# A change to a kernel

A Trainium2 kernel in Tile. Each change is traced through the code before it is run; then its result is given, and at the end why.

## The inputs

From the reference program:

~~~python
D_MODEL = 2048
BATCH = 1
SEQ = 512
DEPTH = 1
MLA_HEADS = 8
MLA_Q_RANK = 512
MLA_KV_RANK = 256
MLA_NOPE_DIM = 128
MLA_ROPE_DIM = 64
MLA_QK_DIM = MLA_NOPE_DIM + MLA_ROPE_DIM
MLA_V_DIM = 128
MLA_WIDTH = MLA_HEADS * MLA_V_DIM
ROPE_THETA = 10000.0
Q_BLOCK = 128
NEG_INF = -1e30
GLA_HEADS = 4
GLA_VALUE_DIM = D_MODEL // 2
GLA_KEY_DIM = GLA_VALUE_DIM // 2
GLA_HEAD_K = GLA_KEY_DIM // GLA_HEADS
GLA_HEAD_V = GLA_VALUE_DIM // GLA_HEADS
GLA_GATE_RANK = 16
GLA_GATE_TAU = 16.0
GLA_CHUNK = 64
MIX_WIDTH = MLA_WIDTH + GLA_VALUE_DIM
IN_SPLITS = (MLA_Q_RANK, MLA_KV_RANK, MLA_ROPE_DIM,
             GLA_KEY_DIM, GLA_KEY_DIM, GLA_VALUE_DIM, GLA_GATE_RANK, GLA_VALUE_DIM)
IN_COLS = sum(IN_SPLITS)
D_FF = -(-8 * D_MODEL // (3 * 256)) * 256
N_MOD = 6
RMS_EPS = 1e-6
kernel_name = "hybrid_mla_gla_sandwich_adaln_block"
_drawn_inputs = setup_inputs
def setup_inputs(seed: int = 0) -> dict:
    key = jax.random.key(seed)
    ks = jax.random.split(key, 24)
    f32 = jnp.float32
    L = DEPTH
    def nrm(k, shape, scale):
        return jax.random.normal(k, shape, f32) * scale
    def gain(k, shape):
        return 1.0 + 0.02 * jax.random.normal(k, shape, f32)
    offsets = jax.random.randint(ks[2], (BATCH, 1), 0, 4096, dtype=jnp.int32)
    positions = offsets + jnp.arange(SEQ, dtype=jnp.int32)[None, :]
    return {
        'x': nrm(ks[0], (BATCH, SEQ, D_MODEL), 1.0),
        'c': nrm(ks[1], (BATCH, D_MODEL), 1.0),
        'positions': positions,
        'w_ada': nrm(ks[3], (L, D_MODEL, N_MOD * D_MODEL), D_MODEL ** -0.5),
        'b_ada': nrm(ks[4], (L, N_MOD * D_MODEL), 0.01),
        'g_pre_mix': gain(ks[5], (L, D_MODEL)),
        'g_post_mix': gain(ks[6], (L, D_MODEL)),
        'w_in': nrm(ks[7], (L, D_MODEL, IN_COLS), D_MODEL ** -0.5),
        'g_q': gain(ks[8], (L, MLA_Q_RANK)),
        'w_uq': nrm(ks[9], (L, MLA_Q_RANK, MLA_HEADS * MLA_QK_DIM), MLA_Q_RANK ** -0.5),
        'g_kv': gain(ks[10], (L, MLA_KV_RANK)),
        'w_uk': nrm(ks[11], (L, MLA_KV_RANK, MLA_HEADS * MLA_NOPE_DIM), MLA_KV_RANK ** -0.5),
        'w_uv': nrm(ks[12], (L, MLA_KV_RANK, MLA_HEADS * MLA_V_DIM), MLA_KV_RANK ** -0.5),
        'w_gate_up': nrm(ks[13], (L, GLA_GATE_RANK, GLA_KEY_DIM), GLA_GATE_RANK ** -0.5),
        'b_gate': nrm(ks[14], (L, GLA_KEY_DIM), 0.1),
        'g_gla': gain(ks[15], (L, GLA_HEAD_V)),
        'w_out': nrm(ks[16], (L, MIX_WIDTH, D_MODEL), MIX_WIDTH ** -0.5),
        'g_pre_ffn': gain(ks[17], (L, D_MODEL)),
        'g_post_ffn': gain(ks[18], (L, D_MODEL)),
        'w_ffn_gate': nrm(ks[19], (L, D_MODEL, D_FF), D_MODEL ** -0.5),
        'w_ffn_up': nrm(ks[20], (L, D_MODEL, D_FF), D_MODEL ** -0.5),
        'w_ffn_down': nrm(ks[21], (L, D_FF, D_MODEL), D_FF ** -0.5),
    }
def setup_inputs(seed=0):
    import zlib
    import numpy as np
    out = dict(_drawn_inputs(seed))
    spreads = {}
    factors = {'g_pre_mix': 3.062,
     'g_post_mix': 5.035,
     'g_q': 8.0,
     'g_kv': 8.0,
     'g_gla': 16.941,
     'g_pre_ffn': 13.057,
     'g_post_ffn': 21.781}
    for name, (base, spread) in spreads.items():
        noise = np.random.default_rng([zlib.crc32(name.encode()), seed]).standard_normal(out[name].shape)
        drawn = base * np.exp(spread * noise) if base else spread * noise
        out[name] = __import__('jax').numpy.asarray(drawn.astype(out[name].dtype))
    for name, factor in factors.items():
        out[name] = (out[name] * factor).astype(out[name].dtype)
    return out
~~~

## The kernel

This version passes the check below.

~~~python
import itertools
import math
from contextlib import ExitStack, contextmanager
import numpy as np
import concourse.bass as bass
import concourse.tile as tile
from concourse import mybir
from concourse._compat import with_exitstack
F32 = mybir.dt.float32
F32R = mybir.dt.float32r
I32 = mybir.dt.int32
AF = mybir.ActivationFunctionType
ALU = mybir.AluOpType
AX = mybir.AxisListType
PSUM = bass.MemoryType.PSUM
DRAM = bass.MemoryType.DRAM
P = 128
S = 512
D = 2048
KT = D // P
DFF = 5632
NFC = DFF // 512
NT = S // P
EPS = 1e-6
MAGIC = 12582912.0
N_T2 = 62
BUFS = {"pr": 3, "pT": 2}
ATT_SCALE = 192.0 ** -0.5
GLA_SCALE = 128.0 ** -0.5
INV2PI = []
_rest = 1.0 / (2.0 * math.pi)
for _ in range(4):
    _e = math.floor(math.log2(abs(_rest)))
    _q = 2.0 ** (_e - 11)
    _c = round(_rest / _q) * _q
    INV2PI.append(_c)
    _rest -= _c
C_BADA, C_GPRE, C_GPOST, C_GPREF, C_GPOSTF, C_GQ, C_GKV, C_GGLA = 0, 96, 112, 128, 144, 160, 164, 166
N_COLS = 168
K_ID, K_MASK, K_U, K_PQ, K_PD, K_DD, K_FREQ = 0, 128, 256, 384, 512, 640, 768
N_CST = 769
def shape_constants():
    cst = np.zeros((P, N_CST), np.float32)
    i = np.arange(P)
    row, col = i[:, None], i[None, :]
    cst[:, K_ID:K_ID + P] = row == col
    cst[:, K_MASK:K_MASK + P] = np.where(col <= row, 0.0, -1e30)
    cst[:, K_U:K_U + P] = np.where((row <= col) & (row // 64 == col // 64), 1.0 / 16.0, 0.0)
    cst[:, K_PQ:K_PQ + P] = row == (col ^ 32)
    cst[:, K_PD:K_PD + P] = (row - 64) == ((col % 64) ^ 32)
    cst[:, K_DD:K_DD + P] = (row - 64) == (col % 64)
    freq = np.array([1.0, 0.7498942017555237, 0.5623413324356079, 0.4216965138912201, 0.3162277638912201, 0.23713736236095428, 0.17782793939113617, 0.1333521455526352, 0.10000000149011612, 0.07498941570520401, 0.05623412877321243, 0.04216964915394783, 0.03162277862429619, 0.0237137358635664, 0.017782794311642647, 0.01333521492779255, 0.009999999776482582, 0.007498942315578461, 0.005623413249850273, 0.0042169648222625256, 0.003162277862429619, 0.0023713738191872835, 0.0017782794311642647, 0.0013335214462131262, 0.0010000000474974513, 0.0007498941849917173, 0.000562341301701963, 0.00042169648804701865, 0.0003162277862429619, 0.0002373713848291114, 0.00017782794020604342, 0.0001333521504420787], np.float32)
    cst[:, K_FREQ] = freq[i % 32]
    sel = np.zeros((P, 2, 4, P), np.float32)
    for b in range(4):
        hit = row == 32 * b + col % 32
        sel[:, 0, b] = hit
        sel[:, 1, b] = np.where(hit, np.where(col % 64 < 32, -1.0, 1.0), 0.0)
    return cst, sel.reshape(P, 1024)
@with_exitstack
def block_kernel(ctx, tc, xT, x, c, pos, w_ada, cols, w_g1, w_kqvr, w_uq, w_uk, w_uv, wg17,
                 w_out, w_fg, w_fu, w_fd, cst, sel, out):
    nc = tc.nc
    ep = ctx.enter_context
    cp = ep(tc.tile_pool(name="cp", bufs=1))
    sp = ep(tc.tile_pool(name="sp", bufs=N_T2))
    wp = ep(tc.tile_pool(name="wp", bufs=4))
    sm = ep(tc.tile_pool(name="sm", bufs=8))
    pp = ep(tc.tile_pool(name="pp", bufs=4, space=PSUM))
    dp = ep(tc.tile_pool(name="dp", bufs=1, space=DRAM))
    V, A, T = nc.vector, nc.scalar, nc.tensor
    dma = nc.sync.dma_start
    dma2 = nc.gpsimd.dma_start
    uid = [0]
    last_dve = [None]
    def nm(s):
        uid[0] += 1
        return f"{s}_{uid[0]}"
    @contextmanager
    def in_order():
        n0 = len(nc.cur_bb.bb.instructions)
        yield
        prev = None
        for i in nc.cur_bb.bb.instructions[n0:]:
            if i.engine == mybir.EngineType.PE:
                if prev is not None:
                    tc.add_manual_dep(i, prev.name, mybir.DependencyInfo(
                        mybir.DependencyClass.NoSync, mybir.DependencyReason.DATA), reason="in order")
                prev = i
    def t2(dt=F32, n=512):
        return sp.tile([P, n], dt, tag="t2k", name=nm("t"))
    def bank(g):
        return pp.tile([P, 512], F32, tag="ps" + g, name=nm("ps"), bufs=4)
    def small(n, tag, bufs=8):
        return sm.tile([P, n], F32, tag=tag, name=nm(tag), bufs=bufs)
    crow = [t2() for _ in range(4)]
    for n in range(4):
        dma(out=crow[n][0:1, :], in_=c[:, n * 512:(n + 1) * 512])
    cs = cp.tile([P, N_CST], F32, name="cs")
    dma(out=cs[:, :P], in_=cst[:, :P])
    pc = cp.tile([P, N_COLS], F32, name="pc")
    dma(out=pc, in_=cols)
    xn = []
    for k in range(KT):
        t = t2()
        dma(out=t, in_=xT[k])
        xn.append(t)
    cB = wp.tile([P, D], F32, tag="wr", name="cB")
    ones = cp.tile([P, P], F32, name="ones")
    V.memset(ones, 1.0)
    bias = cp.tile([P, 4], F32, name="bias")
    V.memset(bias[:, 0:1], math.pi / 2)
    V.memset(bias[:, 1:2], 1.0)
    halfpi_b, one_b = bias[:, 0:1], bias[:, 1:2]
    ident = cs[:, K_ID:K_ID + P]
    dmask = cs[:, K_MASK:K_MASK + P]
    U = cs[:, K_U:K_U + P]
    for n in range(4):
        A.activation(crow[n][0:1, :], crow[n][0:1, :], AF.Silu)
    for n in range(4):
        ps = bank("A")
        T.matmul(ps, lhsT=ones[0:1, :], rhs=crow[n][0:1, :], start=True, stop=True)
        V.tensor_copy(out=cB[:, n * 512:(n + 1) * 512], in_=ps)
    def rsqrt(src, n, w=1):
        v, y, b = small(w, "rv"), small(w, "ry"), small(w, "rb")
        V.tensor_scalar(v, src, 1.0 / n, EPS, op0=ALU.mult, op1=ALU.add)
        A.activation(y, v, AF.Sqrt)
        V.reciprocal(y, y)
        V.scalar_tensor_tensor(out=b, in0=v, scalar=-0.5, in1=y, op0=ALU.mult, op1=ALU.mult)
        V.tensor_tensor(out=b, in0=b, in1=y, op=ALU.mult)
        V.scalar_tensor_tensor(out=y, in0=b, scalar=1.5, in1=y, op0=ALU.add, op1=ALU.mult)
        return y
    def token_sums(sqs, n):
        ps = bank("B")
        for t in range(NT):
            for i, sq in enumerate(sqs):
                T.matmul(ps[:, t:t + 1], lhsT=sq[:, t * P:(t + 1) * P], rhs=ones[:, 0:1],
                         start=(i == 0), stop=(i == len(sqs) - 1))
        r = rsqrt(ps[:, 0:NT], n, NT)
        return diagonals([r[:, t:t + 1] for t in range(NT)])
    def diagonals(columns):
        dg = t2()
        for k, col in enumerate(columns):
            last_dve[0] = V.tensor_scalar(dg[:, k * P:(k + 1) * P], ident, col, None, op0=ALU.mult)
        return dg
    def spread(dg, row=None):
        ps = bank("B")
        row = t2() if row is None else row
        T.matmul(ps, lhsT=ones, rhs=dg, start=True, stop=True)
        A.copy(out=row, in_=ps)
        return row
    def token_rows(sqs, n):
        return spread(token_sums(sqs, n))
    def load_split(src, nkt, ncol):
        raw = wp.tile([P, 2048], F32, tag="wr", name=nm("wr"))
        dma(out=raw[:, :nkt * ncol], in_=src)
        per = 1024 // ncol if ncol <= 1024 else 1
        parts = []
        for k0 in range(0, nkt, per):
            n = min(per, nkt - k0) * ncol
            r = raw[:, k0 * ncol:k0 * ncol + n]
            hi = wp.tile([P, 1024], F32R, tag="wh", name=nm("hi"), bufs=8)
            lo = wp.tile([P, 1024], F32R, tag="wh", name=nm("lo"), bufs=8)
            A.copy(out=hi[:, :n], in_=r)
            V.tensor_tensor(out=lo[:, :n], in0=r, in1=hi[:, :n], op=ALU.subtract)
            for k in range(min(per, nkt - k0)):
                parts.append((hi[:, k * ncol:(k + 1) * ncol], lo[:, k * ncol:(k + 1) * ncol]))
        return parts
    def split(src, hi, lo):
        V.tensor_copy(out=hi, in_=src)
        V.tensor_tensor(out=lo, in0=src, in1=hi, op=ALU.subtract)
    def mm3(ps, lh, rh, start, stop):
        (a, b), (c_, d_) = lh, rh
        T.matmul(ps, lhsT=a, rhs=c_, start=start, stop=False)
        T.matmul(ps, lhsT=a, rhs=d_, start=False, stop=False)
        T.matmul(ps, lhsT=b, rhs=c_, start=False, stop=stop)
    def cut(pair, a, n):
        return pair[0][:, a:a + n], pair[1][:, a:a + n]
    adac = cp.tile([P, 96], F32, name="adac")
    def ada(j):
        raw = wp.tile([P, 2048], F32, tag="wr", name=nm("wr"))
        dma(out=raw, in_=w_ada[j])
        V.tensor_tensor_reduce(out=raw, in0=raw, in1=cB, scale=1.0, scalar=0.0,
                               op0=ALU.mult, op1=ALU.add, accum_out=adac[:, j:j + 1])
    b1 = cp.tile([P, 32], F32, name="b1")
    V.tensor_scalar(b1[:, 0:16], pc[:, 16:32], 1.0, None, op0=ALU.add)
    V.tensor_scalar(b1[:, 16:32], pc[:, 64:80], 1.0, None, op0=ALU.add)
    scol = cp.tile([P, 32], F32, name="scol")
    shcol = cp.tile([P, 32], F32, name="shcol")
    ggcol = cp.tile([P, 32], F32, name="ggcol")
    def mod_cols(i, j0, n):
        o, s = 48 * i, slice(16 * i + j0, 16 * i + j0 + n)
        g = pc[:, (C_GPRE, C_GPREF)[i] + j0:(C_GPRE, C_GPREF)[i] + j0 + n]
        V.tensor_tensor(out=scol[:, s], in0=adac[:, o + 16 + j0:o + 16 + j0 + n], in1=b1[:, s], op=ALU.add)
        V.tensor_tensor(out=scol[:, s], in0=scol[:, s], in1=g, op=ALU.mult)
        V.tensor_tensor(out=shcol[:, s], in0=adac[:, o + j0:o + j0 + n], in1=pc[:, o + j0:o + j0 + n], op=ALU.add)
    def gate_rows(i, rows):
        o = 48 * i + 32
        s = slice(16 * i, 16 * i + 16)
        gp = (C_GPOST, C_GPOSTF)[i]
        V.tensor_tensor(out=ggcol[:, s], in0=adac[:, o:o + 16], in1=pc[:, o:o + 16], op=ALU.add)
        V.tensor_tensor(out=ggcol[:, s], in0=ggcol[:, s], in1=pc[:, gp:gp + 16], op=ALU.mult)
        return [spread(diagonals([ggcol[:, 16 * i + 4 * n + k:16 * i + 4 * n + k + 1] for k in range(4)]), rows[n])
                for n in range(4)]
    part = [None] * 4
    for k in range(KT):
        sq = t2()
        A.activation(sq, xn[k], AF.Square)
        if k < 4:
            part[k] = sq
        else:
            V.tensor_tensor(out=part[k % 4], in0=part[k % 4], in1=sq, op=ALU.add)
    V.tensor_tensor(out=part[0], in0=part[0], in1=part[1], op=ALU.add)
    V.tensor_tensor(out=part[2], in0=part[2], in1=part[3], op=ALU.add)
    V.tensor_tensor(out=part[0], in0=part[0], in1=part[2], op=ALU.add)
    rs = token_rows([part[0]], D)
    behind = last_dve[0]
    for k in range(KT):
        nc.gpsimd.tensor_tensor(out=xn[k], in0=xn[k], in1=rs, op=ALU.mult)
    hT = []
    def modulate(k):
        ada(16 + k)
        ada(k)
        mod_cols(0, k, 1)
        h, hi, lo = t2(), t2(F32R), t2(F32R)
        A.activation(hi, xn[k], AF.Identity, scale=scol[:, k:k + 1], bias=shcol[:, k:k + 1])
        A.activation(h, xn[k], AF.Identity, scale=scol[:, k:k + 1], bias=shcol[:, k:k + 1])
        V.tensor_tensor(out=lo, in0=h, in1=hi, op=ALU.subtract)
        hT.append((hi, lo))
    def evict(pss):
        res = []
        for i, ps in enumerate(pss):
            t = t2()
            (A.copy if i % 2 else V.tensor_copy)(out=t, in_=ps)
            res.append(t)
        return res
    def spill(tiles, name):
        res = []
        for t in tiles:
            d = dp.tile([P, 512], F32, name=nm(name))
            dma2(out=d, in_=t)
            res.append(d)
        return res
    def fetch(d):
        t = t2()
        dma2(out=t, in_=d)
        return t
    def g1_sweep(k0, k1, ahead):
        pss = [bank("A") for _ in range(4)] + [bank("B") for _ in range(3)]
        for k in range(k0, k1):
            if k % 2 == 0:
                w = load_split(w_g1[k // 2], 2, 896)
            if len(hT) < min(KT, k + 1 + ahead):
                modulate(len(hT))
            for b in range(7):
                mm3(pss[b], cut(w[k % 2], b * P, P), hT[k], k == k0, k == k1 - 1)
        return pss
    def two_sweep(c0, q0, q1, token_major, ahead):
        pss = [bank("A") for _ in range(4)] + [bank("B") for _ in range(4)]
        for kq in range(q0, q1):
            for half in range(2):
                w = load_split(w_kqvr[c0 + half, kq], 4, 512)
                for k in range(ahead[2 * (kq - q0) + half]):
                    modulate(len(hT))
                for k in range(4):
                    for b in range(4):
                        first, last = kq == q0 and k == 0, kq == q1 - 1 and k == 3
                        if token_major:
                            mm3(pss[4 * half + b], cut(hT[4 * kq + k], b * P, P), w[k], first, last)
                        else:
                            mm3(pss[4 * half + b], cut(w[k], b * P, P), hT[4 * kq + k], first, last)
        return pss
    def add_up(pss, parts):
        for ps, t in zip(pss, parts):
            V.tensor_tensor(out=t, in0=ps, in1=t, op=ALU.add)
    with tc.issue_after(behind.ins):
        modulate(0)
        g1 = evict(g1_sweep(0, 4, 0))
    qk = evict(two_sweep(0, 0, 2, False, (2, 1, 1, 0)))
    vp = evict(two_sweep(2, 0, 2, True, (1, 1, 1, 2)))
    add_up(g1_sweep(4, KT, 8), g1)
    dma2(out=cs[:, P:], in_=cst[:, P:])
    cq, akr = g1[:6], g1[6]
    def split_new(t):
        hi, lo = t2(F32R), t2(F32R)
        split(t, hi, lo)
        return hi, lo
    def lowrank(tiles, n, g0):
        sqs = [t2() for _ in tiles]
        for t, sq in zip(tiles, sqs):
            A.activation(sq, t, AF.Square)
        r = token_rows(sqs, n)
        for i, t in enumerate(tiles):
            V.scalar_tensor_tensor(out=t, in0=t, scalar=pc[:, g0 + i:g0 + i + 1], in1=r, op0=ALU.mult, op1=ALU.mult)
    lowrank(cq[4:], 256, C_GKV)
    lowrank(cq[:4], 512, C_GQ)
    selt = wp.tile([P, 2048], F32, tag="wr", name="selt")
    dma2(out=selt[:, :1024], in_=sel)
    pi = t2(I32, P)
    for b in range(4):
        dma2(out=pi[32 * b:32 * b + 32, :], in_=pos[b:b + 1].partition_broadcast(32))
    rt = [t2(F32, P) for _ in range(5)]
    ang, al, tt, fr, acc = rt
    ah = t2(F32R, P)
    V.tensor_copy(out=ang, in_=pi)
    V.tensor_scalar(ang, ang, cs[:, K_FREQ:K_FREQ + 1], None, op0=ALU.mult)
    V.tensor_copy(out=ah, in_=ang)
    V.tensor_tensor(out=al, in0=ang, in1=ah, op=ALU.subtract)
    V.tensor_tensor(out=ang, in0=ang, in1=al, op=ALU.subtract)
    def frac(dst, t):
        V.tensor_scalar(fr, t, MAGIC, None, op0=ALU.add)
        V.scalar_tensor_tensor(out=dst, in0=fr, scalar=-MAGIC, in1=t, op0=ALU.add, op1=ALU.subtract)
    first = True
    for part in (ang, al):
        for ci, cc in enumerate(INV2PI):
            V.tensor_scalar(tt, part, cc, None, op0=ALU.mult)
            frac(tt, tt)
            if ci == 0:
                frac(tt, tt)
                V.tensor_scalar(tt, tt, -1.0, None, op0=ALU.mult)
            if first:
                V.tensor_copy(out=acc, in_=tt)
            else:
                V.tensor_tensor(out=acc, in0=acc, in1=tt, op=ALU.add)
            first = False
    frac(acc, acc)
    V.scalar_tensor_tensor(out=tt, in0=acc, scalar=-1.0, in1=acc, op0=ALU.mult, op1=ALU.max)
    A.activation(al, acc, AF.Sin, scale=6.283185)
    A.activation(ang, tt, AF.Sin, scale=-6.283185, bias=halfpi_b)
    for half in range(2):
        pss = [bank("A") for _ in range(4)]
        for kq in (2, 3):
            w = load_split(w_kqvr[half, kq], 4, 512)
            for k in range(4):
                for b in range(4):
                    mm3(pss[b], cut(w[k], b * P, P), hT[4 * kq + k], kq + k == 2, kq + k == 6)
        add_up(pss, qk[4 * half:4 * half + 4])
    qk = spill(qk, "qk")
    def ada_rest():
        for o in (64, 48, 32):
            for i in range(16):
                ada(o + i)
                if o + i == 63:
                    mod_cols(1, 0, 16)
                yield
        while True:
            yield
    more = ada_rest()
    vd, rd = [], []
    def fill_vr():
        for ci in range(4):
            pss = [bank("A") for _ in range(4)]
            k0 = 2 if ci < 2 else 0
            for kq in range(k0, 4):
                w = load_split(w_kqvr[2 + ci, kq], 4, 512)
                for _ in range(3):
                    next(more)
                for k in range(4):
                    for b in range(4):
                        first, last = kq == k0 and k == 0, kq + k == 6
                        if ci < 2:
                            mm3(pss[b], cut(hT[4 * kq + k], b * P, P), w[k], first, last)
                        else:
                            mm3(pss[b], cut(w[k], b * P, P), hT[4 * kq + k], first, last)
                if kq == 3:
                    if ci < 2:
                        add_up(pss, vp[4 * ci:4 * ci + 4])
                        vd.append(spill(vp[4 * ci:4 * ci + 4], "v"))
                    else:
                        for ps in pss:
                            t = t2()
                            A.activation(t, ps, AF.Silu)
                            rd.extend(spill([t], "r"))
                yield
    mixd = [None] * 16
    og = [[None] * 4 for _ in range(NT)]
    mixm = [None] * 8
    def fill_out():
        todo = [(n, q) for n in range(4) for q in range(2)]
        ahead = load_split(w_out[0, 0], 4, 512)
        for i, (n, q) in enumerate(todo):
            w = ahead
            if i < 7:
                ahead = load_split(w_out[todo[i + 1]], 4, 512)
            for _ in range(1 + q):
                next(more)
            if q == 0:
                pss = [bank("A") for _ in range(NT)]
            for t in range(NT):
                for k in range(4):
                    mm3(pss[t], cut(mixm[4 * q + k], t * P, P), w[k], q + k == 0, q + k == 4)
                if q == 1:
                    o = t2()
                    (A.copy if t % 2 else V.tensor_copy)(out=o, in_=pss[t])
                    og[t][n] = spill([o], "og")[0]
                yield
    fills = fill_vr()
    fill = lambda: next(fills, None)
    tabs = []
    for which, src in ((0, ang), (1, al)):
        ps = bank("B")
        for b in range(4):
            T.matmul(ps[:, b * P:(b + 1) * P], lhsT=selt[:, which * 512 + b * P:which * 512 + (b + 1) * P],
                     rhs=src, start=True, stop=True)
        t = t2()
        A.copy(out=t, in_=ps)
        tabs.append(t)
    cosT, sinT = tabs
    def rope(dst, raw_ps, swp_ps):
        V.tensor_tensor(out=dst, in0=raw_ps, in1=cosT, op=ALU.mult)
        s = t2()
        V.tensor_tensor(out=s, in0=swp_ps, in1=sinT, op=ALU.mult)
        V.tensor_tensor(out=dst, in0=dst, in1=s, op=ALU.add)
    krope = t2()
    ps1, ps2 = bank("B"), bank("B")
    T.matmul(ps1, lhsT=cs[:, K_DD:K_DD + P], rhs=akr, start=True, stop=True)
    T.matmul(ps2, lhsT=cs[:, K_PD:K_PD + P], rhs=akr, start=True, stop=True)
    rope(krope, ps1, ps2)
    a17 = t2()
    V.memset(a17[0:32, :], 1.0)
    V.tensor_copy(out=a17[0:16, :], in_=akr[0:16, :])
    ckv = [split_new(t) for t in cq[4:]]
    cqn = [split_new(t) for t in cq[:4]]
    def v_half(half):
        w = load_split(w_uv[half], 2, 512)
        pss = [bank("B") for _ in range(4)]
        for k in range(2):
            for b in range(4):
                mm3(pss[b], cut(ckv[k], b * P, P), w[k], k == 0, k == 1)
        return evict(pss)
    def mla_proj(p):
        w = load_split(w_uq[p], 4, 384)
        pss = [bank("B") for _ in range(3)]
        for k in range(4):
            for b in range(3):
                mm3(pss[b], cut(w[k], b * P, P), cqn[k], k == 0, k == 3)
        qraw = t2()
        A.copy(out=qraw, in_=pss[2])
        qn = evict(pss[:2])
        sw = bank("B")
        T.matmul(sw, lhsT=cs[:, K_PQ:K_PQ + P], rhs=qraw, start=True, stop=True)
        qr = t2()
        rope(qr, qraw, sw)
        w = load_split(w_uk[p], 2, 256)
        pss = [bank("B") for _ in range(2)]
        for k in range(2):
            for b in range(2):
                mm3(pss[b], cut(w[k], b * P, P), ckv[k], k == 0, k == 1)
        return qn, qr, evict(pss)
    def scores(pj, h, i):
        qn, qr, kn = pj
        hh = h % 2
        rows = slice(64 * hh, 64 * hh + 64)
        W = (i + 1) * P
        qs = slice(i * P, (i + 1) * P)
        sc = bank("B")
        T.matmul(sc[:, :W], lhsT=qn[hh][:, qs], rhs=kn[hh][:, :W], start=True, stop=False)
        T.matmul(sc[:, :W], lhsT=qr[rows, qs], rhs=krope[rows, :W], start=False, stop=True)
        V.tensor_tensor(out=sc[:, qs], in0=sc[:, qs], in1=dmask, op=ALU.add)
        mx = small(1, "mx")
        V.tensor_reduce(out=mx, in_=sc[:, :W], axis=AX.X, op=ALU.max)
        V.tensor_scalar(mx, mx, -ATT_SCALE, None, op0=ALU.mult)
        pr = sm.tile([P, 512], F32, tag="pr", name=nm("pr"), bufs=BUFS["pr"])
        sumc = small(1, "sum")
        A.activation(pr[:, :W], sc[:, :W], AF.Exp, scale=ATT_SCALE, bias=mx, accum_out=sumc)
        rc = small(1, "rc")
        V.reciprocal(rc, sumc)
        V.tensor_scalar(pr[:, :W], pr[:, :W], rc, None, op0=ALU.mult)
        return pr
    heads = {}
    def values(pr, vh, h, i):
        W = (i + 1) * P
        qs = slice(i * P, (i + 1) * P)
        pt = bank("B")
        for j in range(i + 1):
            T.transpose(pt[:, j * P:(j + 1) * P], pr[:, j * P:(j + 1) * P], ident)
        pT = sm.tile([P, 512], F32, tag="pT", name=nm("pT"), bufs=BUFS["pT"])
        A.copy(out=pT[:, :W], in_=pt[:, :W])
        if i == 0:
            heads[h] = bank("B")
        po = heads[h]
        for j in range(i + 1):
            T.matmul(po[:, qs], lhsT=vh[j][:, (h % 4) * P:(h % 4 + 1) * P], rhs=pT[:, j * P:(j + 1) * P],
                     start=(j == 0), stop=(j == i))
        if i == NT - 1:
            o = t2()
            A.copy(out=o, in_=po)
            if h < 6:
                mixd[h] = spill([o], "mix")[0]
            else:
                mixm[h] = split_new(o)
    la, attz, gm = [], [], []
    def gla_gates():
        wg = t2()
        dma2(out=wg[:17, :], in_=wg17)
        gpre, gexp = [], []
        for t in range(NT):
            ps = bank("B")
            T.matmul(ps, lhsT=a17[0:17, t * P:(t + 1) * P], rhs=wg[:17, :], start=True, stop=True)
            g = t2()
            A.copy(out=g, in_=ps)
            gpre.append(g)
            e = t2()
            V.scalar_tensor_tensor(out=e, in0=g, scalar=-1.0, in1=g, op0=ALU.mult, op1=ALU.min)
            gexp.append(e)
        for e in gexp:
            A.activation(e, e, AF.Exp)
        for e in gexp:
            A.activation(e, e, AF.Ln, bias=one_b)
        for g, e in zip(gpre, gexp):
            V.scalar_tensor_tensor(out=g, in0=g, scalar=0.0, in1=e, op0=ALU.min, op1=ALU.subtract)
            la.append(g)
        gm.append(t2(I32))
        for t in range(NT):
            V.tensor_scalar(gm[0][:, t * P:(t + 1) * P], U, 16.0, None, op0=ALU.mult)
        for i in range(2):
            z = t2()
            V.memset(z, 0.0)
            attz.append(z)
    pend = []
    LOOK = 2
    def attend(pj, vh, h, i):
        pend.append((scores(pj, h, i), vh, h, i))
        if len(pend) > LOOK:
            values(*pend.pop(0))
    vg = []
    def gla_head(g):
        q_, k_ = fetch(qk[g]), fetch(qk[4 + g])
        if g % 2 == 0:
            vg[:] = [fetch(d) for d in vd[g // 2]]
        vt = list(vg)
        vo = (g % 2) * 256
        yield
        bc = bank("B")
        for t in range(NT):
            T.matmul(bc[:, t * P:(t + 1) * P], lhsT=la[t][:, g * P:(g + 1) * P], rhs=U, start=True, stop=True)
        e1, e2, e3 = t2(), t2(), t2()
        last = small(8, "last")
        bcv = bc.rearrange("p (n c) -> p n c", c=64)
        V.tensor_copy(out=last, in_=bcv[:, :, 63])
        A.activation(e1, bc, AF.Exp)
        A.activation(e2, bc, AF.Exp, scale=-1.0)
        V.tensor_tensor(out=e3.rearrange("p (n c) -> p n c", c=64), in0=bcv,
                        in1=last.unsqueeze(2).to_broadcast([P, 8, 64]), op=ALU.subtract)
        A.activation(e3, e3, AF.Exp, scale=-1.0)
        dec = small(8, "dec")
        A.activation(dec, last, AF.Exp)
        V.scalar_tensor_tensor(out=e1, in0=q_, scalar=GLA_SCALE, in1=e1, op0=ALU.mult, op1=ALU.mult)
        V.tensor_tensor(out=e2, in0=k_, in1=e2, op=ALU.mult)
        V.tensor_tensor(out=e3, in0=k_, in1=e3, op=ALU.mult)
        yield
        at = bank("B")
        for t in range(NT):
            s = slice(t * P, (t + 1) * P)
            T.matmul(at[:, s], lhsT=e2[:, s], rhs=e1[:, s], start=True, stop=True)
        az = attz[g % 2]
        V.copy_predicated(out=az, mask=gm[0], data=at)
        kd = bank("B")
        for t in range(NT):
            s = slice(t * P, (t + 1) * P)
            T.transpose(kd[:, s], e3[:, s], ident)
        kdT = t2()
        A.copy(out=kdT, in_=kd)
        yield
        st = [t2() for _ in range(4)]
        state = lambda n: st[(n - 1) // 2][:, ((n - 1) % 2) * 256:((n - 1) % 2) * 256 + 256]
        for tp in range(2):
            ds = [bank("B"), bank("B")]
            for t in (2 * tp, 2 * tp + 1):
                for par in range(2):
                    n = 2 * t + par
                    if n == 7:
                        continue
                    T.matmul(ds[par][:, (t % 2) * 256:(t % 2) * 256 + 256],
                             lhsT=kdT[64 * par:64 * par + 64, t * P:(t + 1) * P],
                             rhs=vt[t][64 * par:64 * par + 64, vo:vo + 256], start=True, stop=True)
            for n in range(4 * tp, min(4 * tp + 4, 7)):
                d = ds[n % 2][:, ((n // 2) % 2) * 256:((n // 2) % 2) * 256 + 256]
                if n == 0:
                    V.tensor_copy(out=state(1), in_=d)
                else:
                    V.scalar_tensor_tensor(out=state(n + 1), in0=state(n), scalar=dec[:, n:n + 1], in1=d,
                                           op0=ALU.mult, op1=ALU.add)
            yield
        rg = [fetch(rd[2 * g + b]) for b in range(2)]
        po = [bank("B"), bank("B")]
        sqs = [t2(), t2()]
        for b in range(2):
            vs = slice(vo + b * P, vo + (b + 1) * P)
            for t in range(NT):
                T.matmul(po[b][:, t * P:(t + 1) * P], lhsT=vt[t][:, vs], rhs=az[:, t * P:(t + 1) * P],
                         start=(t == 0), stop=False)
            for n in range(1, 8):
                T.matmul(po[b][:, n * 64:(n + 1) * 64], lhsT=state(n)[:, b * P:(b + 1) * P],
                         rhs=e1[:, n * 64:(n + 1) * 64], start=False, stop=(n == 7))
            A.activation(sqs[b], po[b], AF.Square)
            yield
        dg = token_sums(sqs, 256)
        yield
        r = spread(dg)
        for b in range(2):
            o = t2()
            V.scalar_tensor_tensor(out=o, in0=po[b], scalar=pc[:, C_GGLA + b:C_GGLA + b + 1], in1=r,
                                   op0=ALU.mult, op1=ALU.mult)
            V.tensor_tensor(out=o, in0=o, in1=rg[b], op=ALU.mult)
            mixg[2 * g + b] = o
    mixg = [None] * 8
    gens = [gla_head(g) for g in range(4)]
    for p in range(4):
        if p % 2 == 0:
            vh = v_half(p // 2)
        pj = mla_proj(p)
        for u in range(8):
            attend(pj, vh, 2 * p + u // 4, u % 4)
            if u % 3 == 1:
                fill()
            if p == 3 and u in (0, 3):
                for h in range(u, u + 3):
                    mixm[h] = split_new(fetch(mixd[h]))
            if p == 3 and u == 2:
                gla_gates()
            if p == 3 and u == 5:
                next(gens[0])
                next(gens[0])
    while pend:
        values(*pend.pop(0))
    for _ in fills:
        pass
    chunks = fill_out()
    with in_order():
        for slot in range(19):
            for g in range(4):
                if 0 <= slot - 4 * g < 7:
                    next(gens[g], None)
                    next(chunks)
                if slot == 4 * g - 2:
                    next(gens[g])
                    next(gens[g])
        for _ in chunks:
            pass
    ggm = gate_rows(0, [sm.tile([P, 512], F32, tag=t, name=nm("gg"), bufs=BUFS[t]) for t in ("pr", "pr", "pT", "pT")])
    x1d = [dp.tile([P, D], F32, name=f"x1d{t}") for t in range(NT)]
    mixg = [split_new(o) for o in mixg]
    osum = cp.tile([P, 16], F32, name="osum")
    hT = [(t2(F32R), t2(F32R)) for _ in range(KT)]
    def second_norm(t):
        v = small(1, "v1")
        V.tensor_reduce(out=v, in_=osum[:, 4 * t:4 * t + 4], axis=AX.X, op=ALU.add)
        v = rsqrt(v, D)
        xs = small(4, "xs")
        xt = wp.tile([P, 2048], F32, tag="wr", name=nm("wr"))
        dma(out=xt, in_=x[t])
        for n in range(4):
            xs_ = xt[:, n * 512:(n + 1) * 512]
            V.scalar_tensor_tensor(out=og[t][n], in0=og[t][n], scalar=v, in1=xs_, op0=ALU.mult, op1=ALU.add)
            dma2(out=x1d[t][:, n * 512:(n + 1) * 512], in_=og[t][n])
            A.activation(xs_, og[t][n], AF.Square, accum_out=xs[:, n:n + 1])
        v2 = small(1, "v2")
        V.tensor_reduce(out=v2, in_=xs, axis=AX.X, op=ALU.add)
        v2 = rsqrt(v2, D)
        dg = t2(F32, P)
        V.tensor_scalar(dg, ident, v2, None, op0=ALU.mult)
        for n in range(4):
            ps = bank("B")
            for k in range(4):
                T.matmul(ps[:, k * P:(k + 1) * P], lhsT=og[t][n][:, k * P:(k + 1) * P], rhs=dg, start=True, stop=True)
            h2 = t2()
            for k in range(4):
                kk = 4 * n + k
                A.activation(h2[:, k * P:(k + 1) * P], ps[:, k * P:(k + 1) * P], AF.Identity,
                             scale=scol[:, 16 + kk:17 + kk], bias=shcol[:, 16 + kk:17 + kk])
            for k in range(4):
                hi, lo = hT[4 * n + k]
                h, s = h2[:, k * P:(k + 1) * P], slice(t * P, (t + 1) * P)
                V.tensor_copy(out=hi[:, s], in_=h)
                V.tensor_tensor(out=lo[:, s], in0=h, in1=hi[:, s], op=ALU.subtract)
    for th in range(2):
        toks = (2 * th, 2 * th + 1)
        for n in range(4):
            pss = {t: bank("A") for t in toks}
            for q in range(2):
                w = load_split(w_out[n, 2 + q], 4, 512)
                for k in range(4):
                    for t in toks:
                        mm3(pss[t], cut(mixg[4 * q + k], t * P, P), w[k], q + k == 0, q + k == 4)
            for t in toks:
                o = og[t][n] = fetch(og[t][n])
                V.tensor_tensor(out=o, in0=pss[t], in1=o, op=ALU.add)
                sq = t2()
                A.activation(sq, o, AF.Square, accum_out=osum[:, 4 * t + n:4 * t + n + 1])
                nc.gpsimd.tensor_tensor(out=o, in0=o, in1=ggm[n], op=ALU.mult)
        for t in toks:
            second_norm(t)
    facc = [[None] * 4 for _ in range(NT)]
    def up_group(wsrc, c_, pss, s):
        for kq in range(4):
            w = load_split(wsrc[c_, kq], 4, 512)
            for k in range(4):
                hh = tuple(v[:, s] for v in hT[4 * kq + k])
                for b in range(4):
                    mm3(pss[b][:, s], cut(w[k], b * P, P), hh, kq + k == 0, kq + k == 6)
    def down_group(c_, gu):
        for n in range(4):
            w = load_split(w_fd[c_, n], 4, 512)
            for t in range(NT):
                ps = bank("AB"[t % 2])
                for k in range(4):
                    mm3(ps, cut(gu[k], t * P, P), w[k], k == 0, k == 3)
                if c_ == 0:
                    facc[t][n] = t2()
                    V.tensor_copy(out=facc[t][n], in_=ps)
                else:
                    V.tensor_tensor(out=facc[t][n], in0=ps, in1=facc[t][n], op=ALU.add)
    def silu_all(pg):
        res = []
        for ps in pg:
            s = t2()
            A.activation(s, ps, AF.Silu)
            res.append(s)
        return res
    def gated(sg, pu):
        res = []
        for s, ps in zip(sg, pu):
            V.tensor_tensor(out=s, in0=ps, in1=s, op=ALU.mult)
            hi, lo = t2(F32R), t2(F32R)
            A.copy(out=hi, in_=s)
            V.tensor_tensor(out=lo, in0=s, in1=hi, op=ALU.subtract)
            res.append((hi, lo))
        return res
    every = slice(0, 512)
    pg, pu = [bank("A") for _ in range(4)], [bank("B") for _ in range(4)]
    for s in (slice(0, 256), slice(256, 512)):
        up_group(w_fg, 0, pg, s)
        up_group(w_fu, 0, pu, s)
    gu = gated(silu_all(pg), pu)
    for c_ in range(1, NFC):
        pg = [bank("A") for _ in range(4)]
        up_group(w_fg, c_, pg, every)
        sg = silu_all(pg)
        if c_ in (2, 3, 4, 5):
            for i in range(4):
                ada(80 + 4 * (c_ - 2) + i)
        if c_ < NFC - 1:
            down_group(c_ - 1, gu)
        pu = [bank("B") for _ in range(4)]
        up_group(w_fu, c_, pu, every)
        if c_ == NFC - 1:
            ggf = gate_rows(1, [None] * 4)
            down_group(c_ - 1, gu)
        gu = gated(sg, pu)
    wl = []
    for n in range(4):
        raw = wp.tile([P, 2048], F32, tag="wr", name=nm("wr"))
        dma(out=raw, in_=w_fd[NFC - 1, n])
        row = []
        for k in range(4):
            hi, lo = t2(F32R), t2(F32R)
            r = raw[:, k * 512:(k + 1) * 512]
            A.copy(out=hi, in_=r)
            nc.gpsimd.tensor_tensor(out=lo, in0=r, in1=hi, op=ALU.subtract)
            row.append((hi, lo))
        wl.append(row)
    fsum = cp.tile([P, 16], F32, name="fsum")
    for t in range(NT):
        xt = wp.tile([P, 2048], F32, tag="wr", name=nm("wr"))
        dma(out=xt, in_=x1d[t])
        for n in range(4):
            ps = bank("AB"[t % 2])
            for k in range(4):
                mm3(ps, cut(gu[k], t * P, P), wl[n][k], k == 0, k == 3)
            f = facc[t][n]
            V.tensor_tensor(out=f, in0=ps, in1=f, op=ALU.add)
            sq = t2()
            A.activation(sq, f, AF.Square, accum_out=fsum[:, 4 * t + n:4 * t + n + 1])
            nc.gpsimd.tensor_tensor(out=f, in0=f, in1=ggf[n], op=ALU.mult)
        v = small(1, "v1")
        V.tensor_reduce(out=v, in_=fsum[:, 4 * t:4 * t + 4], axis=AX.X, op=ALU.add)
        v = rsqrt(v, D)
        for n in range(4):
            f = facc[t][n]
            V.scalar_tensor_tensor(out=f, in0=f, scalar=v, in1=xt[:, n * 512:(n + 1) * 512],
                                   op0=ALU.mult, op1=ALU.add)
            dma(out=out[t, :, n * 512:(n + 1) * 512], in_=f)
def pieces(w, kq, nc):
    k, n = w.shape
    return w.reshape(k // (P * kq), kq, P, n // nc, nc).transpose(3, 0, 2, 1, 4).reshape(
        n // nc, k // (P * kq), P, kq * nc)
def lay_out(i):
    a = {}
    x = np.asarray(i["x"])[0]
    a["xT"] = x.T.reshape(KT, P, S)
    a["x"] = x.reshape(NT, P, D)
    a["c"] = np.asarray(i["c"])
    a["pos"] = np.asarray(i["positions"]).reshape(4, P)
    a["w_ada"] = np.asarray(i["w_ada"])[0].T.reshape(96, P, D)
    colsrc = [i[n] for n in ("b_ada", "g_pre_mix", "g_post_mix", "g_pre_ffn", "g_post_ffn", "g_q", "g_kv", "g_gla")]
    a["cols"] = np.concatenate([np.asarray(v)[0].reshape(-1, P).T for v in colsrc], axis=1)
    w = np.asarray(i["w_in"])[0]
    g1 = np.concatenate([w[:, :768], w[:, 2880:2896], np.zeros((D, 48), w.dtype), w[:, 768:832]], axis=1)
    a["w_g1"] = pieces(g1, 2, 896)[0]
    kqvr = np.concatenate([w[:, 832:2880], w[:, 2896:3920]], axis=1)
    a["w_kqvr"] = pieces(kqvr, 4, 512)
    uq = np.asarray(i["w_uq"])[0].reshape(512, 4, 2, 192)
    uq = np.concatenate([uq[..., :128].reshape(512, 4, 256), uq[..., 128:].reshape(512, 4, 128)], axis=2)
    a["w_uq"] = pieces(uq.reshape(512, 1536), 4, 384)[:, 0]
    a["w_uk"] = pieces(np.asarray(i["w_uk"])[0], 2, 256)[:, 0]
    a["w_uv"] = pieces(np.asarray(i["w_uv"])[0], 2, 512)[:, 0]
    a["wg17"] = np.concatenate([np.asarray(i["w_gate_up"])[0], np.asarray(i["b_gate"])], axis=0)
    a["w_out"] = pieces(np.asarray(i["w_out"])[0], 4, 512)
    a["w_fg"] = pieces(np.asarray(i["w_ffn_gate"])[0], 4, 512)
    a["w_fu"] = pieces(np.asarray(i["w_ffn_up"])[0], 4, 512)
    a["w_fd"] = pieces(np.asarray(i["w_ffn_down"])[0], 4, 512).transpose(1, 0, 2, 3)
    a["cst"], a["sel"] = shape_constants()
    return {k: np.ascontiguousarray(v) for k, v in a.items()}
def kernel(**inputs):
    import concourse.bacc as bacc
    from concourse.bass_utils import run_bass_kernel_spmd
    nc = bacc.Bacc("TRN2", target_bir_lowering=False, num_devices=1)
    arrays = lay_out(inputs)
    args = [nc.dram_tensor(n, v.shape, mybir.dt.from_np(v.dtype), kind="ExternalInput").ap()
            for n, v in arrays.items()]
    args.append(nc.dram_tensor("y", (NT, P, D), F32, kind="ExternalOutput").ap())
    with tile.TileContext(nc) as tc:
        block_kernel(tc, *args)
    r = run_bass_kernel_spmd(nc, [arrays], core_ids=[0])
    return r.results[0]["y"].reshape(1, S, D)
~~~

## The check

Each version is built for the chip and then run in the instruction-level simulator with its race detector on. The run must end, and the outputs must be finite and agree with the reference within bounds. A version can fail by a data race, a semaphore race, a deadlock, NaN or inf, wrong values, a read of memory that it has not written, or a refusal by the build. The simulator fills memory that was never written with NaN and refuses most reads of bytes that still belong to an earlier tile. Tile gives a tile its slot at its first write; tiles of one tag take their slots in the order in which the code first writes them, while other ready work may be reordered; a deadlock over slots is found when the kernel is built.

## Change 1, to the kernel above

~~~diff
--- before.py
+++ after.py
@@ -660,6 +660,7 @@
         v2 = rsqrt(v2, D)
         dg = t2(F32, P)
         V.tensor_scalar(dg, ident, v2, None, op0=ALU.mult)
+        yield
         for n in range(4):
             ps = bank("B")
             for k in range(4):
@@ -674,31 +675,41 @@
                 h, s = h2[:, k * P:(k + 1) * P], slice(t * P, (t + 1) * P)
                 V.tensor_copy(out=hi[:, s], in_=h)
                 V.tensor_tensor(out=lo[:, s], in0=h, in1=hi[:, s], op=ALU.subtract)
+            yield
+    norms = iter(())
+    def advance(n):
+        for _ in range(n):
+            next(norms, None)
+    def out_group(n, toks, steps=0):
+        pss = {t: bank("A") for t in toks}
+        for q in range(2):
+            w = load_split(w_out[n, 2 + q], 4, 512)
+            for k in range(4):
+                for t in toks:
+                    mm3(pss[t], cut(mixg[4 * q + k], t * P, P), w[k], q + k == 0, q + k == 4)
+            advance(steps)
+        for t in toks:
+            o = og[t][n] = fetch(og[t][n])
+            V.tensor_tensor(out=o, in0=pss[t], in1=o, op=ALU.add)
+            A.activation(pss[t], o, AF.Square, accum_out=osum[:, 4 * t + n:4 * t + n + 1])
+            nc.gpsimd.tensor_tensor(out=o, in0=o, in1=ggm[n], op=ALU.mult)
+    for n in range(0):
+        out_group(n, range(NT))
     for th in range(2):
         toks = (2 * th, 2 * th + 1)
-        for n in range(4):
-            pss = {t: bank("A") for t in toks}
-            for q in range(2):
-                w = load_split(w_out[n, 2 + q], 4, 512)
-                for k in range(4):
-                    for t in toks:
-                        mm3(pss[t], cut(mixg[4 * q + k], t * P, P), w[k], q + k == 0, q + k == 4)
-            for t in toks:
-                o = og[t][n] = fetch(og[t][n])
-                V.tensor_tensor(out=o, in0=pss[t], in1=o, op=ALU.add)
-                sq = t2()
-                A.activation(sq, o, AF.Square, accum_out=osum[:, 4 * t + n:4 * t + n + 1])
-                nc.gpsimd.tensor_tensor(out=o, in0=o, in1=ggm[n], op=ALU.mult)
-        for t in toks:
-            second_norm(t)
+        for n in range(0, 4):
+            out_group(n, toks, 2)
+        advance(10)
+        norms = itertools.chain(*[second_norm(t) for t in toks])
     facc = [[None] * 4 for _ in range(NT)]
-    def up_group(wsrc, c_, pss, s):
+    def up_group(wsrc, c_, pss, s, steps=0):
         for kq in range(4):
             w = load_split(wsrc[c_, kq], 4, 512)
             for k in range(4):
                 hh = tuple(v[:, s] for v in hT[4 * kq + k])
                 for b in range(4):
                     mm3(pss[b][:, s], cut(w[k], b * P, P), hh, kq + k == 0, kq + k == 6)
+            advance(steps)
     def down_group(c_, gu):
         for n in range(4):
             w = load_split(w_fd[c_, n], 4, 512)
@@ -730,8 +741,8 @@
     every = slice(0, 512)
     pg, pu = [bank("A") for _ in range(4)], [bank("B") for _ in range(4)]
     for s in (slice(0, 256), slice(256, 512)):
-        up_group(w_fg, 0, pg, s)
-        up_group(w_fu, 0, pu, s)
+        up_group(w_fg, 0, pg, s, 2)
+        up_group(w_fu, 0, pu, s, 2)
     gu = gated(silu_all(pg), pu)
     for c_ in range(1, NFC):
         pg = [bank("A") for _ in range(4)]
~~~

### Trace

1. The hunks in order.
- `second_norm` gains a `yield` after `dg` is built and one at the end of each `n` trip, so it becomes a generator. It touches, among others, tags `t2k`, `wr`, `psB`, and tiles `hT`, `og`, `x1d`.
- `norms`, `advance` and `out_group` are new. `out_group` holds the old projection loop, calls `advance(steps)` after each `q`, and sends the Square output to `pss[t]` (tag `psA`) instead of a fresh `t2`.
- `for n in range(0)` is an empty loop.
- The `th` loop calls `out_group(n, toks, 2)` four times, then `advance(10)`, then builds a new chain of `second_norm` generators.
- `up_group` gains `steps` and calls `advance(steps)` after each `kq`.
- The two chunk-0 calls, into `pg` (`psA`) and `pu` (`psB`), pass 2.

2. How many `next` calls does one norm take? `second_norm(t)` yields once after `V.tensor_scalar(dg, ident, v2, ...)` and once after each of `n` = 0..3, so five. No work follows the fifth yield. `itertools.chain` passes from one generator to the next inside a single `next`, so two tokens take exactly ten calls. Call 1 is the head of the first token, 2 to 5 are its `n` = 0..3, call 6 is the head of the second token, and 7 to 10 are its `n` = 0..3. The generators take `t` as an argument, so late binding does not confuse tokens.

3. Trip `th` = 0: `norms` is `iter(())`, so each `advance` does nothing. Tokens 0 and 1 are projected and `norms` becomes the chain for 0 and 1. Trip `th` = 1: each `out_group` offers 2 calls after each of two `q`, four per `n`. Calls 1 to 4 run in `n` = 0, 5 to 8 in `n` = 1, and 9 and 10 after `q` = 0 of `n` = 2. The remaining calls and `advance(10)` return `None`. All the head reads, `osum[:, 4*t:4*t+4]` and `og[t][n]`, were written in trip 0. Then `norms` is replaced by the chain for tokens 2 and 3. The old chain is exhausted by then, so no work is dropped.

4. Is the Square output into `pss[t]` legal and ordered? `A.activation(pss[t], o, AF.Square, accum_out=...)` reads SBUF and writes fp32 to PSUM, which the Trainium skill's PSUM page allows ScalarE with a 4-byte dtype. The preceding `V.tensor_tensor(out=o, in0=pss[t], in1=o)` reads that bank; the Square reads `o` from that instruction, so the Square follows it. The gpsimd multiply rewrites `o` and touches no PSUM. This closes on the data dependence through `o`.

5. Do the `t2k` slots hold out in trip 1, with 62? At call 5 the live tiles are 16 for `mixg` (8 pairs), 32 for `hT`, 8 for `og[0]` and `og[1]`, 2 for the fetched `og[2][0]` and `og[3][0]`, one `dg` and one `h2`: 60. After call 5, `og[0]` frees 4, and the two fetches of `n` = 1 and the second `dg` fit. `xt` in tag `wr` is used only before the first yield, so it does not straddle one. No slot problem here.

6. Do `psB` slots hold out in trip 1? The only `psB` users there are the norm's `ps` tiles, one at a time, each read by the four Identity activations. The `A` tiles are `pss`, two per group. This is fine.

7. Now the tail, with the chain for tokens 2 and 3 not yet advanced. Eight banks are named: `pg, pu = [bank("A") for _ in range(4)], [bank("B") for _ in range(4)]`. A slot is taken at the first write, so `pu` holds nothing yet. `up_group(w_fg, 0, pg, slice(0, 256), 2)` writes `pg` only. Its matmuls read `hT` columns 0 to 255, tokens 0 and 1, written already. Its four `kq` trips run two calls each: calls 1 to 8. Call 8 is token 3, `n` = 1. The norm's `ps` tiles find free `psB` slots during this call.

8. What remains is calls 9 and 10: token 3, `n` = 2 and 3, filling `hT[8..15]` columns 384 to 511. They come in `up_group(w_fu, 0, pu, slice(0, 256), 2)`. In its trip `kq` = 0 the order is: the mm3 loop over `k` and `b`, then `advance(steps)`. The mm3 loop first writes `pu[0]`, `pu[1]`, `pu[2]`, `pu[3]`. Tag `psB` has `bufs=4`, so all four slots are now `pu`'s.

9. Call 9 then does `ps = bank("B")` and `T.matmul(ps[:, k * P:(k + 1) * P], ...)`. Is a slot available to it? `psB` first writes go in code order, so this `ps` follows the four `pu` tiles and needs one of them released. A `pu` tile is released after its last accessor, which is in `gated(silu_all(pg), pu)`: `V.tensor_tensor(out=s, in0=ps, in1=s, ...)`. That read needs the second half to have been accumulated into `pu`, by `up_group(w_fu, 0, pu, slice(256, 512), 2)`.

10. Does the second half depend on call 9? It takes `hh = tuple(v[:, s] for v in hT[4 * kq + k])` with `s` = 256..511, and `kq` = 2 and 3 read `hT[8..15]`. Columns 384 to 511 of `hT[8..11]` are written by call 9 and of `hT[12..15]` by call 10. The chain is: call 9's `ps` waits for a `pu` slot; the slot waits for `gated`; `gated` waits for the second-half matmuls; those wait for `hT[8..11]`, which waits on call 9's `ps`. That is a cycle.

11. Can reordering break it? The order of first writes within one tag is fixed, and `pu`'s four precede call 9's `ps`. Other ready work may move, yet none of it frees a `psB` slot: the `ps` tiles of calls 1 to 8 were all allocated earlier and their release merely let `pu` in. The count leaves it two calls short: 8 calls before `pu`'s first write against 10 needed. The old code ran both norms entirely before `pu` was first written.

12. The remaining edits are harmless: `range(0)` emits nothing, and later `up_group` calls use `steps=0`. Nothing earlier would fail: the data reads of steps 3 and 4 are ordered and the slots of steps 5 and 6 suffice. The cycle of step 10 is on every schedule, and slot deadlocks are found at build time. Forecast: a deadlock over the `psB` slots.

Verdict before the run: it deadlocks (chance of passing: 3 in 100).

### Result

The version deadlocked.

~~~text
DeadlockException: Deadlock detected!
Tile ps_1392_6537 (needed by I-6538, InstMatmult from kernel.py::667) is waiting for a slot of tag 'psB' of pool 'pp' (bufs=4); all of that tag's slots are held by ps_1329_6057, ps_1330_6058, ps_1331_6059, ps_1332_6060.
Tile hi_1432_6981 (needed by I-6983, InstTensorCopy from kernel.py::164) is waiting for a slot of tag 'wh' of pool 'wp' (bufs=8); all of that tag's slots are held by hi_1422_6865, hi_1424_6869, hi_1427_6923, hi_1429_6927, lo_1423_6866, lo_1425_6870, lo_1428_6924, lo_1430_6928.
Tile wr_1446_7153 (needed by I-7154, InstDMACopy from kernel.py::156) is waiting for a slot of tag 'wr' of pool 'wp' (bufs=4); all of that tag's slots are held by cB_116, wr_1431_6979, wr_1436_7037, wr_1441_7095.
If the tiles on a line above must be live at the same time, raise bufs= for their tag or give some of them another tag.
  line 834, in kernel: with tile.TileContext(nc) as tc:
~~~

## Trying a fix

Steps 8 to 10 found this fault: `ps_1392_6537` is call 9's `ps`, and `ps_1329_6057` to `ps_1332_6060`, the holders of `psB`, are the four `pu` tiles. A repair must make all ten calls before `pu` is first written; `w_fg`'s first sweep has room.

~~~diff
--- before.py
+++ after.py
@@ -742,5 +742,5 @@
     pg, pu = [bank("A") for _ in range(4)], [bank("B") for _ in range(4)]
     for s in (slice(0, 256), slice(256, 512)):
-        up_group(w_fg, 0, pg, s, 2)
+        up_group(w_fg, 0, pg, s, 3)
         up_group(w_fu, 0, pu, s, 2)
     gu = gated(silu_all(pg), pu)
~~~

Four trips of three calls offer twelve, so the ten end inside the first `w_fg` sweep, which reads only columns 0 to 255 and writes only `psA`. Every norm `ps` then precedes `pu`, and the later `advance` calls do nothing. At that point `mixg` is finished, so 32 `hT` tiles, at most eight `og` tiles and a few temporaries fit in 62 slots. The remaining risk is a fault hidden by the deadlock, such as the Square written to PSUM. Chance of passing: 90 in 100.

The patched version passed the check.

The run confirms that all ten calls before the first write of `pu` let the build finish, with outputs within bounds; the patched version was not run on a chip. It cures the fault for the check. Calls 9 and 10 give up their place between `w_fu`'s matmuls. "A repair must" is too strong: copying `pu`'s first half out after its sweep, with calls 9 and 10 moved behind that copy and new tiles for the second half, should free slots too; it is untested. `advance(2)` after the `w_fg` call is another place, untested.

## Why change 1 failed

The rule is the message's slot rule plus the given order of first writes within a tag: when tiles fill every slot of a tag, no later tile of that tag may be needed before one of them is released. In the passing kernel `second_norm` was a plain function, called for both tokens of each pair and finished before `pu` was written, so its `psB` tiles always came first.

On a chip. The build stops while the instructions are being ordered, so no program exists and nothing reaches a chip.

The trace in hindsight. Steps 7 to 11 decided it, and the patched version bears them out: with the ten calls ahead of `pu` the deadlock is gone.

Step 5 is false in its count: "8 for `og[0]` and `og[1]`" and the total "60". `og[0][0..2]` have their last reads in calls 2 to 4, so five of those tiles remain and the total is 57. "After call 5, `og[0]` frees 4" is likewise false: only `og[0][3]` is left to free. The conclusion that 62 slots suffice is unaffected, and the patched version was built with them.

The Square output to PSUM of step 4 and the slots of steps 5 and 6 also went through the check once the deadlock no longer hid them.

To carry over. When work is cut into a generator and advanced between matmul groups, count its remaining steps at the first write of tiles that fill a tag the generator also uses. Check whether those tiles' release depends on the remaining steps.
